# A change to a kernel

A Trainium2 kernel in raw Bass. Each change is traced through the code before it is run; then its result is given, and at the end why.

## The inputs

From the reference program:

~~~python
D_MODEL = 1024
BATCH = 1
SEQ = 1024
DEPTH = 1
DEC_BATCH = 1
DEC_SEQ = 64
PAST_LEN = 1024
CHUNK = 64
N_META = 16
HEAD_DIM = 64
A_HEADS = D_MODEL // HEAD_DIM
A_KV_HEADS = A_HEADS // 8
WINDOW = 128
WIN_CHUNKS = WINDOW // CHUNK
B_HEADS = D_MODEL // HEAD_DIM
B_KV_HEADS = 1
IDX_HEADS = 8
IDX_DIM = 64
TOPK_MAX = 256
Q_BLOCK = 128
INDEX_SCALE = (IDX_HEADS * IDX_DIM) ** -0.5
D_FF = 4 * D_MODEL
META_SLOTS = 2 * A_KV_HEADS + 2 * B_KV_HEADS
SPLIT_SIZES = (A_HEADS * HEAD_DIM, A_KV_HEADS * HEAD_DIM, A_KV_HEADS * HEAD_DIM,
               B_HEADS * HEAD_DIM, B_KV_HEADS * HEAD_DIM, B_KV_HEADS * HEAD_DIM,
               IDX_HEADS * IDX_DIM, IDX_DIM, IDX_HEADS, D_MODEL, D_MODEL)
D_IN = (A_HEADS + 2 * A_KV_HEADS + B_HEADS + 2 * B_KV_HEADS) * HEAD_DIM + IDX_HEADS * IDX_DIM + IDX_DIM + IDX_HEADS + 2 * D_MODEL
EPS = 1e-6
kernel_name = "hybrid_swa_sink_dsa_stream_step"
_drawn_inputs = setup_inputs
def setup_inputs(seed: int = 0) -> dict:
    key = jax.random.key(seed)
    ks = jax.random.split(key, 20)
    f32 = jnp.float32
    win = min(WINDOW, PAST_LEN)
    nrm = lambda k, shape, sc=1.0: jax.random.normal(k, shape, f32) * sc
    gain = lambda k: 1.0 + 0.05 * jax.random.normal(k, (DEPTH, D_MODEL), f32)
    return {
        "x_prompt": nrm(ks[0], (BATCH, SEQ, D_MODEL)),
        "x_sample": nrm(ks[1], (DEC_BATCH, DEC_SEQ, D_MODEL)),
        "cache_k_a": nrm(ks[2], (DEPTH, DEC_BATCH, win, A_KV_HEADS, HEAD_DIM)),
        "cache_v_a": nrm(ks[3], (DEPTH, DEC_BATCH, win, A_KV_HEADS, HEAD_DIM)),
        "cache_k_b": nrm(ks[4], (DEPTH, DEC_BATCH, PAST_LEN, B_KV_HEADS, HEAD_DIM)),
        "cache_v_b": nrm(ks[5], (DEPTH, DEC_BATCH, PAST_LEN, B_KV_HEADS, HEAD_DIM)),
        "cache_ki_b": nrm(ks[6], (DEPTH, DEC_BATCH, PAST_LEN, IDX_DIM)),
        "cache_meta": nrm(ks[7], (DEPTH, DEC_BATCH, N_META, META_SLOTS, HEAD_DIM)),
        "meta_tokens": nrm(ks[8], (N_META, D_MODEL)),
        "g_pre_mix": gain(ks[9]),
        "w_in": nrm(ks[10], (DEPTH, D_MODEL, D_IN), D_MODEL ** -0.5),
        "attn_sinks": nrm(ks[11], (DEPTH, A_HEADS), 0.5),
        "w_o": nrm(ks[12], (DEPTH, D_MODEL, D_MODEL), D_MODEL ** -0.5),
        "g_post_mix": gain(ks[13]),
        "g_pre_mlp": gain(ks[14]),
        "w_up": nrm(ks[15], (DEPTH, D_MODEL, D_FF), D_MODEL ** -0.5),
        "w_down": nrm(ks[16], (DEPTH, D_FF, D_MODEL), D_FF ** -0.5),
        "g_post_mlp": gain(ks[17]),
    }
def setup_inputs(seed=0):
    import zlib
    import numpy as np
    out = dict(_drawn_inputs(seed))
    spreads = {}
    factors = {'attn_sinks': 6.13}
    for name, (base, spread) in spreads.items():
        noise = np.random.default_rng([zlib.crc32(name.encode()), seed]).standard_normal(out[name].shape)
        drawn = base * np.exp(spread * noise) if base else spread * noise
        out[name] = __import__('jax').numpy.asarray(drawn.astype(out[name].dtype))
    for name, factor in factors.items():
        out[name] = (out[name] * factor).astype(out[name].dtype)
    return out
~~~

## The kernel

This version passes the check below. Parts that the changes do not touch are left out, as marked.

~~~python
from contextlib import ExitStack
import concourse.bass as bass
from concourse import mybir
F32 = mybir.dt.float32
F32R = mybir.dt.float32r
ALU = mybir.AluOpType
ACT = mybir.ActivationFunctionType
P = 128
D = 1024
KT = D // P
HD = 64
HEADS = 16
CHUNK = 64
N_PROMPT, N_SAMPLE, N_META = 1024, 64, 16
# ... lines 15 to 18 left out
PAST = 1024
WINDOW = 128
IDX_HEADS = 8
# ... lines 22 to 24 left out
RAW, STAGE, BANKS, SCORES = 4, 3, 4, 4
INDEX_SCALE = (IDX_HEADS * HD) ** -0.5
# ... lines 27 to 54 left out
def weight_signals(top, nc):
    sem = lambda n: top.enter_context(nc.semaphore(n))
    return {"loaded": [sem(f"p2_w_loaded{i}") for i in range(RAW)], "hi_done": sem("p2_w_hi_done"), "lo_done": sem("p2_w_lo_done")}
def load_weight_unit(act, ws, w_raw, w_in, n):
    ch, k = divmod(n, KT)
# ... lines 60 to 68 left out
def input_norm(nc, top, c, xT, b2, ws, ps, w_in, x_prompt, x_sample, meta_tokens, g_pre_mix):
    w_raw, w_hi, w_lo = b2["w_raw"], b2["w_hi"], b2["w_lo"]
    xT_hi, xT_lo = xT
    with ExitStack() as ctx:
        sb = lambda n, s, d=F32: ctx.enter_context(nc.sbuf_tensor(n, s, d))
        sem = lambda n: top.enter_context(nc.semaphore(n))
# ... lines 75 to 147 left out
                    act.activation(std[:n, t:t + 1], sum_sq[:n, t:t + 1], ACT.Sqrt, bias=c["eps"][:n, :],
                                   scale=1.0 / D).then_inc(std_ready, 1)
                    if t >= 1:
                        split_hi(t - 1)
                        first_weights_hi(t - 1)
                split_hi(TILES - 1)
            @block.vector
            def _(dve):
                for f in range(KT):
                    for half in range(2):
                        dve.memset(c["q_scale"][half * HD:(half + 1) * HD, f:f + 1], HD ** -0.5 / slope(2 * f + half))
                def split_lo(t):
                    for g in range(2):
                        dve.wait_ge(hi_done, 2 * t + g + 1)
                        n = tile_tokens(t)
                        src = ps[:, (2 * t + g) % 4, :].rearrange("p (k n) -> p k n", k=4)[:, :, 0:n]
                        dst = (slice(None), slice(4 * g, 4 * g + 4), toks(t))
                        dve.tensor_tensor(xT_lo[dst], src, xT_hi[dst].bitcast(F32), ALU.subtract).then_inc(lo_done, 1)
                for t in range(TILES):
                    n = tile_tokens(t)
                    dve.wait_ge(std_ready, t + 1)
                    dve.reciprocal(rstd_0[:n, t:t + 1], std[:n, t:t + 1]).then_inc(rstd_ready, 1)
                    dve.tensor_scalar(mean_sq[:n, t:t + 1], sum_sq[:n, t:t + 1], 1.0 / D, EPS, ALU.mult, ALU.add).then_inc(rstd_ready, 1)
                    dve.wait_ge(rstd_ready, 2 * t + 2)
                    refine_rstd(dve, refined, 3 * t, rstd[:n, t:t + 1], rstd_0[:n, t:t + 1], mean_sq[:n, t:t + 1],
                                newton[:n, t:t + 1])
                    if t == 0:
                        dve.wait_ge(gains_loaded, 16)
                    if t >= 2:
                        dve.wait_ge(transposed, 2 * t - 2)
                    dve.scalar_tensor_tensor(out=x_norm[:n, t % 2, :], in0=x_in[:n, t % 2, :], scalar=rstd[:n, t:t + 1],
                                             in1=gain[:n, :], op0=ALU.mult, op1=ALU.mult).then_inc(normed, 1)
                    if t >= 1:
                        split_lo(t - 1)
                split_lo(TILES - 1)
            @block.tensor
            def _(pe):
                pe.wait_ge(const_ready, 2)
                for t in range(TILES):
                    n = tile_tokens(t)
                    pe.wait_ge(normed, t + 1)
                    for g in range(2):
                        u = 2 * t + g
                        if u >= 4:
                            pe.wait_ge(lo_done, u - 3)
                        for k in range(4):
                            last = pe.transpose(ps[:, u % 4, k * P:k * P + n],
                                                x_norm[:n, t % 2, (4 * g + k) * P:(4 * g + k + 1) * P],
                                                c["ident"][:n, :n])
                        last.then_inc(transposed, 1)
TOKEN_MAJOR, GATE, FEATURE_MAJOR = "token-major", "gate", "feature-major"
CHUNKS = [(TOKEN_MAJOR, T_COLS)]
CHUNKS += [(FEATURE_MAJOR, [(QI, 512)])]
CHUNKS += [(FEATURE_MAJOR, [(QB + 512 * j, 512)]) for j in range(2)]
CHUNKS += [(FEATURE_MAJOR, [(QA + 512 * j, 512)]) for j in range(2)]
CHUNKS += [(GATE, [(GA + 512 * j, 512)]) for j in range(4)]
# ... lines 204 to 216 stand in the diff
def selection_buffers(ctx, nc):
    sb = lambda n, s, d=F32: ctx.enter_context(nc.sbuf_tensor(n, s, d))
    return {
        "score": sb("score", [P, SCORES, N_META + N_QUERY]),
        "top8": sb("top8", [P, 2, 8]),
        "dist": sb("dist", [P, N_PROMPT + P]),
    }
def weight_buffers(ctx, nc, weights):
    sb = lambda n, s, d=F32: ctx.enter_context(nc.sbuf_tensor(n, s, d))
    return {"w_raw": sb("w_raw", [P, RAW, 512]), "w_hi": sb("w_hi", [P, 2, KT, 512], F32R),
            "w_lo": weights[:].rearrange("p (a k n) -> p a k n", a=2, k=KT)}
def projection_buffers(ctx, nc):
    sb = lambda n, s, d=F32: ctx.enter_context(nc.sbuf_tensor(n, s, d))
    return {
        "stage": sb("stage", [P, STAGE, 512]),
        "w_idx": sb("w_idx", [P, TILES, IDX_HEADS]),
        "kp": sb("kp", [P, 2, N_PROMPT], F32R),
        "ks": sb("ks", [P, 2, N_QUERY], F32R),
        "rel": sb("rel", [P, 2, N_QUERY]),
        "q_raw": sb("q_raw", [P, IDX_HEADS, P]),
        "q_st": sb("q_st", [P, IDX_HEADS, P], F32R),
    }
def projection(nc, top, c, xT, b2, ws, sel, kv, raw, ps, w_in, caches, cache_ki_b, attn_sinks, t_scr, q_scr, gate_scr, dist_scr):
    xT_hi, xT_lo = xT
    N_CH = len(CHUNKS)
    cache_k_a, cache_v_a, cache_k_b, cache_v_b, cache_meta = caches
    sets = operand_sets(kv, raw)
    GROUPS = key_groups(sets)
    SLOT_BASE = [sum(g[2] for g in GROUPS[:j]) for j in range(len(GROUPS))]
    sem = lambda n: top.enter_context(nc.semaphore(n))
    w_raw, w_hi, w_lo, stage, w_idx, kp, ks, rel, q_raw, q_st = (
        b2[n] for n in ("w_raw", "w_hi", "w_lo", "stage", "w_idx", "kp", "ks", "rel", "q_raw", "q_st"))
    score, top8, dist = sel["score"], sel["top8"], sel["dist"]
    k_raw = rel[:].rearrange("p a b -> p (a b)").rearrange("p (j u d) -> p j u d", u=2, d=HD)
    ps_idx = ps[:, 5:8, :].rearrange("p b n -> p (b n)")
    w_loaded, w_hi_done, w_lo_done = ws["loaded"], ws["hi_done"], ws["lo_done"]
    group_done, group_out = sem("p2_group_done"), sem("p2_group_out")
    wi_copied = sem("p2_wi_copied")
    stored = [sem(f"p2_stored{i}") for i in range(STAGE)]
    k_loaded, k_turned, k_hi_done, k_lo_done = (sem(f"p2_k_{n}") for n in ("loaded", "turned", "hi_done", "lo_done"))
    q_loaded, q_hi_done, q_lo_done = sem("p2_q_loaded"), sem("p2_q_hi_done"), sem("p2_q_lo_done")
    idx_done, rel_done, weighted, added = sem("p2_idx_done"), sem("p2_rel_done"), sem("p2_weighted"), sem("p2_added")
    dist_iota, dist_ready = sem("p2_dist_iota"), sem("p2_dist_ready")
    first_masks = sem("p2_first_masks")
    select_step = [sem("p2_select_even"), sem("p2_select_odd")]
    mask_ready = sem("p2_mask_ready")
    mask_stored = [sem(f"p2_mask_stored{i}") for i in range(SCORES)]
    def stores(u):
        return 16 * (u // STAGE + 1)
    prompt_loaded, sample_loaded = sem("p3_prompt_loaded"), sem("p3_sample_loaded")
    PROMPT_LOADS, SAMPLE_LOADS = 3, 7
    kt_hi_done, kt_lo_done, kt_turned, kt_copied = (sem(f"p3_k_{n}") for n in ("hi_done", "lo_done", "turned", "copied"))
    v_hi_done, v_lo_done = sem("p3_v_hi_done"), sem("p3_v_lo_done")
    sinks_loaded, band_iota, band_step = sem("p3_sinks_loaded"), sem("p3_band_iota"), sem("p3_band_step")
    def set_loaded(eng, s):
        eng.wait_ge(prompt_loaded, 16 * PROMPT_LOADS)
        if sets[s][3]:
            eng.wait_ge(sample_loaded, 16 * SAMPLE_LOADS)
    MASKS = 2 + len(INDEX_TILES)
    def mask_slot(n):
        return (n + 2) % SCORES
    def slot_free(eng, n):
        if n >= SCORES:
# ... lines 280 to 286 stand in the diff
    K_GROUPS = [(0, 4, P, kp, 0), (4, 4, P, kp, 512), (8, 4, P, ks, 0), (12, 4, P, ks, 512), (16, 1, N_SAMPLE, ks, PAST)]
    with nc.Block() as block:
        @block.sync
        def _(sp):
            def store(ch, g):
                kind, segs = CHUNKS[ch]
                f, t0, n = groups_of(ch)[g]
                u = GROUP_BASE[ch] + g
                sp.wait_ge(group_out, u + 1)
                src = stage[:, u % STAGE, :]
                if kind == TOKEN_MAJOR:
                    sp.dma_start(t_scr[t0:t0 + n, :], src[:n, 0:T_WIDTH]).then_inc(stored[u % STAGE], 16)
                elif kind == GATE:
                    col = segs[0][0] - GA
                    sp.dma_start(gate_scr[t0:t0 + n, col:col + 512], src[:n, :]).then_inc(stored[u % STAGE], 16)
                else:
                    row = QT_ROW[segs[0][0]] + f * P
                    sp.dma_start(q_scr[row:row + P, t0:t0 + n], src[:, 0:n]).then_inc(stored[u % STAGE], 16)
            def all_stored(ch):
                for u in range(GROUP_BASE[ch + 1] - STAGE, GROUP_BASE[ch + 1]):
                    sp.wait_ge(stored[u % STAGE], stores(u))
            def load_q(i):
                t = INDEX_TILES[i]
                r = tile_rows(t)
                src = q_scr[2048:2560, t * P:t * P + r].rearrange("(h d) n -> d h n", d=HD)
                for half in range(2):
                    sp.dma_start(q_raw[half * HD:(half + 1) * HD, :, 0:r], src).then_inc(q_loaded, 16)
            def store_mask(n, t):
                sp.wait_ge(mask_ready, n + 1)
                w = N_META + keys_seen(t)
                sp.dma_start(dist_scr[t, 0:tile_rows(t), 0:w], score[:tile_rows(t), mask_slot(n), 0:w])\
                  .then_inc(mask_stored[mask_slot(n)], 16)
            store_mask(0, 0)
            store_mask(1, 1)
            mask_at, LATE_MASKS = {4: [0], 6: [1], 7: [2], 8: [3]}, [4, 5, 6]
# ... lines 322 to 328 stand in the diff
                if ch == 0:
                    all_stored(0)
                    for half in range(2):
                        sp.dma_start(k_raw[:, 0:8, half, :],
                                     t_scr[0:N_PROMPT, T_KI:T_KI + HD].rearrange("(j p) d -> p j d", p=P)).then_inc(k_loaded, 16)
                        sp.dma_start(k_raw[:, 8:16, half, :],
# ... lines 335 to 343 stand in the diff
            sp.wait_ge(group_done, GROUP_BASE[N_CH])
            sp.wait_ge(added, IDX_HEADS * len(INDEX_TILES))
            new = slice(N_PROMPT, N_QUERY)
            T_KV = T_KI
            for j in range(0, 8, 4):
                sp.dma_start(raw["p"][:, j:j + 4, :], t_scr[P * j:P * (j + 4), 0:T_KV].rearrange("(j p) d -> p j d", p=P))\
                  .then_inc(prompt_loaded, 16)
            sp.dma_start(raw["m"][:], t_scr[N_QUERY:N_TOK, 0:T_KV]).then_inc(prompt_loaded, 16)
            sp.dma_start(raw["n"][0:HD], t_scr[new, 0:T_KV]).then_inc(sample_loaded, 16)
            sp.dma_start(raw["n"][HD:P], t_scr[new, 0:T_KV]).then_inc(sample_loaded, 16)
            sp.dma_start(raw["cm"][:], cache_meta[0, 0].rearrange("m s d -> m (s d)")).then_inc(sample_loaded, 16)
            for i, cache in enumerate((cache_k_a, cache_v_a)):
                sp.dma_start(raw["ca"][:, i, :], cache[0, 0].rearrange("n h d -> n (h d)")).then_inc(sample_loaded, 16)
            for i, cache in enumerate((cache_k_b, cache_v_b)):
                sp.dma_start(raw["cb"][:, i], cache[0, 0, :, 0, :].rearrange("(j p) d -> p j d", p=P)).then_inc(sample_loaded, 16)
            sp.dma_start(kv["sinks"][:], attn_sinks[0:1, :].to_broadcast([P, HEADS])).then_inc(sinks_loaded, 16)
            for i in LATE_MASKS:
                store_mask(i + 2, INDEX_TILES[i])
            for n in range(MASKS - SCORES, MASKS):
                sp.wait_ge(mask_stored[mask_slot(n)], 16 * (n // SCORES + 1))
        @block.scalar
        def _(act):
            def split_hi(n):
                ch, k = divmod(n, KT)
                w = unit_cols(ch)
                act.wait_ge(w_loaded[n % RAW], weight_loads(n))
                if ch >= 2:
                    act.wait_ge(group_done, GROUP_BASE[ch - 1])
                act.activation(w_hi[:, ch % 2, k, 0:w], w_raw[:, n % RAW, 0:w], ACT.Copy).then_inc(w_hi_done, 1)
                if n + RAW - 1 < N_CH * KT and n >= 1:
                    load_weight_unit(act, ws, w_raw, w_in, n + RAW - 1)
            def evacuate(ch, g):
                kind, segs = CHUNKS[ch]
                f, t0, n = groups_of(ch)[g]
                u = GROUP_BASE[ch] + g
                act.wait_ge(group_done, u + 1)
                if u >= STAGE:
                    act.wait_ge(stored[u % STAGE], stores(u - STAGE))
                dst = stage[:, u % STAGE, :]
                bank = ps[:, u % BANKS, :]
                if kind == TOKEN_MAJOR:
                    t = t0 // P
                    act.activation(w_idx[:n, t, :], bank[:n, T_WI:T_WI + IDX_HEADS], ACT.Copy, scale=INDEX_SCALE)\
                       .then_inc(wi_copied, 1)
                    act.activation(dst[:n, 0:T_WIDTH], bank[:n, 0:T_WIDTH], ACT.Copy).then_inc(group_out, 1)
                elif kind == GATE:
                    act.activation(dst[:n, :], bank[:n, :], ACT.Sigmoid).then_inc(group_out, 1)
                elif segs[0][0] == QI:
                    act.activation(dst[:, 0:n], bank[:, 0:n], ACT.Copy).then_inc(group_out, 1)
                else:
                    pair = (QT_ROW[segs[0][0]] % D) // P + f
                    act.activation(dst[:, 0:n], bank[:, 0:n], ACT.Copy,
                                   scale=c["q_scale"][:, pair:pair + 1]).then_inc(group_out, 1)
            def keys_hi(j):
                _, tiles, n, dst, col = K_GROUPS[j]
                act.wait_ge(k_turned, j + 1)
                act.activation(dst[:, 0, col:col + tiles * n], ps[:, 4, 0:tiles * n], ACT.Copy).then_inc(k_hi_done, 1)
            def queries_hi(i):
                r = tile_rows(INDEX_TILES[i])
                act.wait_ge(q_loaded, 32 * (i + 1))
                if i >= 1:
                    act.wait_ge(idx_done, IDX_HEADS * i)
                act.activation(q_st[:, :, 0:r], q_raw[:, :, 0:r], ACT.Copy).then_inc(q_hi_done, 1)
            def relu(i, h):
                n, r = keys_seen(INDEX_TILES[i]), tile_rows(INDEX_TILES[i])
                v = IDX_HEADS * i + h
                act.wait_ge(idx_done, v + 1)
                if v >= 2:
                    act.wait_ge(added, v - 1)
                act.activation(rel[:r, v % 2, 0:n], ps_idx[:r, 0:n], ACT.Relu).then_inc(rel_done, 1)
                if i == 0:
                    return
                act.wait_ge(rel_done, v + 1)
                act.activation(rel[:r, v % 2, 0:n], rel[:r, v % 2, 0:n], ACT.Copy,
                               scale=w_idx[:r, INDEX_TILES[i], h:h + 1]).then_inc(weighted, 1)
            for n in range(KT, KT + RAW - 1):
# ... lines 420 to 433 stand in the diff
            for j, group in enumerate(GROUPS):
                s, first, n, rows, _ = group
                set_loaded(act, s)
                act.activation(raw["k_twice_hi"][0:rows, SLOT_BASE[j]:SLOT_BASE[j] + n], key_source(sets, group), ACT.Copy)\
                   .then_inc(kt_hi_done, 1)
            for s in range(len(sets)):
                for rows, slot, n, src in value_parts(sets, s):
                    act.activation(sets[s][1][rows, slot:slot + n, 0:HD], src, ACT.Copy).then_inc(v_hi_done, 1)
            for j, (s, first, n, rows, col) in enumerate(GROUPS):
                act.wait_ge(kt_turned, j + 1)
                act.activation(sets[s][0][:, :, col:col + n * rows], ps[:, 2 * (j % 4):2 * (j % 4) + 2, 0:n * rows], ACT.Copy)\
                   .then_inc(kt_copied, 1)
        @block.gpsimd
        def _(pool):
            def split_lo(n):
                ch, k = divmod(n, KT)
                w = unit_cols(ch)
                pool.wait_ge(w_hi_done, n + 1)
# ... lines 452 to 466 stand in the diff
                t = INDEX_TILES[i]
                n, r = keys_seen(t), tile_rows(t)
                v = IDX_HEADS * i + h
                pool.wait_ge(weighted, v + 1 - IDX_HEADS)
                pool.wait_ge(w_lo_done, KT * (i + INDEX_CHUNK + 1) + min(h + 2, KT))
                pool.wait_ge(q_lo_done, i + 1)
                out = score[:r, mask_slot(i + 2), N_META:N_META + n]
                if h == 0:
                    slot_free(pool, i + 2)
                    pool.tensor_copy(out, rel[:r, v % 2, 0:n]).then_inc(added, 1)
                else:
                    pool.wait_ge(added, v)
                    pool.tensor_tensor(out, out, rel[:r, v % 2, 0:n], ALU.add).then_inc(added, 1)
            pool.iota(dist[:], pattern=[[-1, N_PROMPT + P]], base=N_PROMPT, channel_multiplier=1,
# ... lines 481 to 491 stand in the diff
            for j, group in enumerate(GROUPS):
                s, first, n, rows, _ = group
                set_loaded(pool, s)
                pool.wait_ge(kt_hi_done, j + 1)
                at = (slice(0, rows), slice(SLOT_BASE[j], SLOT_BASE[j] + n))
                pool.tensor_tensor(raw["k_twice_lo"][at], key_source(sets, group), raw["k_twice_hi"][at].bitcast(F32),
                                   ALU.subtract).then_inc(kt_lo_done, 1)
            parts, shifted = 0, False
            for s in range(len(sets)):
                for rows, slot, n, src in value_parts(sets, s):
                    parts += 1
                    pool.wait_ge(v_hi_done, parts)
                    if rows.start or shifted:
                        pool.wait_ge(v_lo_done, parts - 1)
                    shifted = rows.start > 0
                    pool.tensor_tensor(sets[s][1][rows, slot:slot + n, HD:P], src,
                                       sets[s][1][rows, slot:slot + n, 0:HD].bitcast(F32), ALU.subtract).then_inc(v_lo_done, 1)
            pool.wait_ge(v_lo_done, parts)
            pool.iota(kv["dist_a"][:, N_META:], pattern=[[-1, 2 * P]], base=P, channel_multiplier=1,
                      allow_small_or_imprecise_dtypes=True).then_inc(band_iota, 1)
        @block.vector
        def _(dve):
            dve.wait_ge(dist_iota, 1)
            dve.scalar_tensor_tensor(out=dist[:], in0=dist[:], scalar=-1.0, in1=dist[:], op0=ALU.mult,
                                     op1=ALU.max).then_inc(dist_ready, 1)
            dve.memset(score[:, :, 0:N_META], 0.0).then_inc(dist_ready, 1)
            dve.wait_ge(dist_ready, 2)
            for t in range(2):
                n = keys_seen(t)
                dve.tensor_copy(score[:, mask_slot(t), N_META:N_META + n], dist[:, N_PROMPT - t * P:N_PROMPT - t * P + n]).then_inc(first_masks, 1)
                dve.wait_ge(first_masks, t + 1)
                dve.memset(score[0:CHUNK, mask_slot(t), N_META + n - CHUNK:N_META + n], FAR).then_inc(mask_ready, 1)
            for j, (_, tiles, n, dst, col) in enumerate(K_GROUPS):
                dve.wait_ge(k_hi_done, j + 1)
                dve.tensor_tensor(dst[:, 1, col:col + tiles * n], ps[:, 4, 0:tiles * n],
                                  dst[:, 0, col:col + tiles * n].bitcast(F32), ALU.subtract).then_inc(k_lo_done, 1)
            steps = [0, 0]
            def ready(i):
                t = INDEX_TILES[i]
                n, r, slot = keys_seen(t), tile_rows(t), mask_slot(i + 2)
                work = score[:r, slot, N_META:N_META + n]
                if i == 0:
                    dve.wait_ge(wi_copied, TILES)
                    for h in range(IDX_HEADS):
                        dve.wait_ge(rel_done, h + 1)
                        if h == 0:
                            dve.tensor_scalar(work, rel[:r, h % 2, 0:n], w_idx[:r, t, h:h + 1], None, ALU.mult).then_inc(added, 1)
                        else:
                            dve.wait_ge(added, h)
                            dve.scalar_tensor_tensor(out=work, in0=rel[:r, h % 2, 0:n], scalar=w_idx[:r, t, h:h + 1], in1=work,
                                                     op0=ALU.mult, op1=ALU.add).then_inc(added, 1)
                dve.wait_ge(added, IDX_HEADS * (i + 1))
                if t < SAMPLE_TILE:
                    dve.memset(score[0:CHUNK, slot, N_META + n - CHUNK:N_META + n], UNSEEN).then_inc(select_step[i % 2], 1)
                    steps[i % 2] += 1
                return work
            def finish(i, work):
                t = INDEX_TILES[i]
# ... lines 550 to 558 left out
            while len(first) < len(INDEX_TILES):
                first.append(first[-2] + ROUNDS)
            works = {}
            for at in range(first[-1] + ROUNDS):
                live = [i for i in range(len(INDEX_TILES)) if first[i] <= at < first[i] + ROUNDS]
# ... lines 564 to 566 left out
                for i in live:
                    if steps[i % 2]:
                        dve.wait_ge(select_step[i % 2], steps[i % 2])
                    dve.max(top8[:tile_rows(INDEX_TILES[i]), i % 2], works[i]).then_inc(select_step[i % 2], 1)
                    steps[i % 2] += 1
                for i in live:
                    dve.wait_ge(select_step[i % 2], steps[i % 2])
                    dve.match_replace(works[i], top8[:tile_rows(INDEX_TILES[i]), i % 2], works[i], TAKEN)\
# ... lines 575 to 587 left out
            dve.memset(da[:, 0:N_META], 0.0).then_inc(band_step, 1)
            dve.memset(da0[:, 0:N_META], 0.0).then_inc(band_step, 1)
            dve.wait_ge(band_step, 3)
            dve.memset(da[0:CHUNK, N_META + 3 * CHUNK:N_META + 4 * CHUNK], FAR).then_inc(band_step, 1)
            dve.memset(da[CHUNK:P, N_META:N_META + CHUNK], FAR).then_inc(band_step, 1)
            dve.wait_ge(sinks_loaded, 16)
            for h in range(HEADS):
                dve.tensor_scalar(kv["sinks_scaled"][:, h:h + 1], sinks[:, h:h + 1], 1.0 / slope(h), None, ALU.mult)
            dve.wait_ge(band_step, 5)
            dve.tensor_copy(da0[:, N_META:], da[:, N_META + P:])
        @block.tensor
        def _(pe):
            def group(ch, g):
                kind = CHUNKS[ch][0]
                f, t0, n = groups_of(ch)[g]
                u = GROUP_BASE[ch] + g
                if u >= BANKS:
                    pe.wait_ge(group_out, u - BANKS + 1)
                for k in range(KT):
                    x_hi, x_lo = xT_hi[:, k, t0:t0 + n], xT_lo[:, k, t0:t0 + n]
                    if kind == FEATURE_MAJOR:
                        wh, wl = w_hi[:, ch % 2, k, f * P:(f + 1) * P], w_lo[:, ch % 2, k, f * P:(f + 1) * P]
                        out, terms = ps[:, u % BANKS, 0:n], ((wh, x_hi), (wh, x_lo), (wl, x_hi))
                    else:
                        w = unit_cols(ch)
                        wh, wl = w_hi[:, ch % 2, k, 0:w], w_lo[:, ch % 2, k, 0:w]
                        out, terms = ps[:n, u % BANKS, 0:w], ((x_hi, wh), (x_hi, wl), (x_lo, wh))
                    for j, (a, b) in enumerate(terms):
                        last = pe.matmul(out, a, b, start=(k == 0 and j == 0), stop=(k == KT - 1 and j == 2))
                last.then_inc(group_done, 1)
            def turn_keys(j):
                first, tiles, n, _, _ = K_GROUPS[j]
                if j == 0:
                    pe.wait_ge(k_loaded, 16 * 6)
                if j >= 1:
                    pe.wait_ge(k_lo_done, j)
                for a in range(tiles):
                    last = pe.transpose(ps[:, 4, a * n:(a + 1) * n],
                                        k_raw[:n, first + a, :, :].rearrange("p u d -> p (u d)"), c["ident"][:n, :n])
                last.then_inc(k_turned, 1)
            def index_scores(i, h):
                t = INDEX_TILES[i]
                n, r = keys_seen(t), tile_rows(t)
                v = IDX_HEADS * i + h
                if h == 0:
                    pe.wait_ge(q_lo_done, i + 1)
                if i == 0 and h == 0:
                    pe.wait_ge(k_lo_done, len(K_GROUPS))
                if v >= 1:
                    pe.wait_ge(rel_done, v)
                keys = kp if t < SAMPLE_TILE else ks
                for n0 in range(0, n, 512):
                    n1 = min(n, n0 + 512)
                    for part in range(2):
                        last = pe.matmul(ps_idx[:r, n0:n1], q_st[:, h, 0:r], keys[:, part, n0:n1],
                                         start=(part == 0), stop=(part == 1))
                last.then_inc(idx_done, 1)
            for ch in range(N_CH):
                pe.wait_ge(w_lo_done, KT * (ch + 1))
# ... lines 647 to 654 stand in the diff
            pe.wait_ge(group_out, GROUP_BASE[N_CH])
            for j, (s, first, n, rows, _) in enumerate(GROUPS):
                if j >= 4:
                    pe.wait_ge(kt_copied, j - 3)
                for part, (keys, split) in enumerate(((raw["k_twice_hi"], kt_hi_done), (raw["k_twice_lo"], kt_lo_done))):
                    pe.wait_ge(split, j + 1)
                    for a in range(n):
                        src = keys[0:rows, SLOT_BASE[j] + a].rearrange("p t d -> p (t d)")
                        last = pe.transpose(ps[:, 2 * (j % 4) + part, a * rows:(a + 1) * rows],
                                            src.bitcast(F32) if part == 0 else src, c["ident"][0:rows, 0:rows])
                last.then_inc(kt_turned, 1)
def band_width(t):
    return P if t == 0 else (2 * P if t < SAMPLE_TILE else WINDOW + N_SAMPLE)
def key_columns(branch, t):
    return N_META + (band_width(t) if branch == 0 else keys_seen(t))
def key_tiles(branch, t):
    w = key_columns(branch, t)
    tiles = [(0, N_META, 0)]
    if branch == 0 and t == SAMPLE_TILE:
        return tiles + [(N_META, P, 1), (w - P, P, 2)]
    if branch == 0:
        return tiles + [(N_META + P * j, P, t + j + 1 - (t > 0)) for j in range(band_width(t) // P)]
    if t == SAMPLE_TILE:
        return tiles + [(N_META + P * j, P, j + 1) for j in range(8)] + [(w - P, P, 9)]
    return tiles + [(N_META + P * j, P, j + 1) for j in range(t + 1)]
KV_COPIES = 13
def operand_buffers(ctx, nc):
    sb = lambda n, s, d=F32: ctx.enter_context(nc.sbuf_tensor(n, s, d))
    T_KV = T_KI
    return {
        "p": sb("raw_p", [P, 8, T_KV]),
        "m": sb("raw_m", [N_META, T_KV]),
        "cm": sb("raw_cm", [N_META, T_KV]),
        "n": sb("raw_n", [P, T_KV]),
        "ca": sb("raw_ca", [P, 2, 2 * HD]),
        "cb": sb("raw_cb", [P, 2, 8, HD]),
        "k_twice_hi": sb("k_twice_hi", [P, 43, 2, HD], F32R),
        "k_twice_lo": sb("k_twice_lo", [P, 43, 2, HD]),
    }
def operand_sets(kv, raw):
    sets = []
    def add_set(k, v, tiles, k_col, v_col, cached=None):
        cols = (slice(k_col, k_col + HD), slice(v_col, v_col + HD))
        if cached is None:
            sets.append((k, v, tiles, None, [(raw["m"][:, q], raw["p"][:, :, q], None) for q in cols]))
        else:
            sets.append((k, v, tiles, N_SAMPLE, [(raw["cm"][:, q], cached[i], raw["n"][:, q]) for i, q in enumerate(cols)]))
    for g in range(2):
        add_set(kv["k_a_p"][:, g], kv["v_a_p"][:, g], 8, T_KA + HD * g, T_VA + HD * g)
    add_set(kv["k_b_p"][:], kv["v_b_p"][:], 8, T_KB, T_VB)
    for g in range(2):
        add_set(kv["k_a_s"][:, g], kv["v_a_s"][:, g], 1, T_KA + HD * g, T_VA + HD * g,
                [raw["ca"][:, i:i + 1, HD * g:HD * (g + 1)] for i in range(2)])
    add_set(kv["k_b_s"][:], kv["v_b_s"][:], 8, T_KB, T_VB, [raw["cb"][:, i] for i in range(2)])
    return sets
def key_groups(sets):
# ... lines 711 to 735 left out
def attention(nc, top, c, ps, kv, wo_raw, wo_loaded, w_o, q_scr, gate_scr, dist_scr, merged_scr, t_scr, caches, outs):
    with ExitStack() as ctx:
        sb = lambda n, s, d=F32: ctx.enter_context(nc.sbuf_tensor(n, s, d))
        sem = lambda n: top.enter_context(nc.semaphore(n))
# ... lines 740 to 760 left out
        q_loaded, q_hi_done, q_lo_done = sem("p3_q_loaded"), sem("p3_q_hi_done"), sem("p3_q_lo_done")
# ... lines 762 to 802 left out
        with nc.Block() as block:
            @block.sync
            def _(sp):
                def load_q(s):
                    t, branch = SECTIONS[s]
                    r = tile_rows(t)
                    if s >= 1:
                        sp.wait_ge(q_lo_done, s)
                    src = q_scr[branch * D:(branch + 1) * D, t * P:t * P + r].rearrange("(h d) n -> d h n", d=HD)
                    for half in range(2):
                        sp.dma_start(q_raw[half * HD:(half + 1) * HD, :, 0:r], src).then_inc(q_loaded, 16)
# ... lines 814 to 825 left out
                load_q(0)
                load_dist(0)
                load_gates(0)
                copy = lambda dst, src: sp.dma_start(dst, src).then_inc(kv["stored"], 16)
# ... lines 830 to 844 left out
                for s, (t, branch) in enumerate(SECTIONS):
                    if s + 1 < len(SECTIONS):
                        load_q(s + 1)
# ... lines 848 to 856 left out
                sp.wait_ge(kv["stored"], 16 * KV_COPIES)
                sp.wait_ge(wo_loaded, 16 * KT)
            @block.gpsimd
            def _(pool):
                def split_queries(s):
# ... lines 862 to 869 left out
                    pool.tensor_tensor(st, q_raw[HD:, :, 0:r], st.bitcast(F32), ALU.subtract).then_inc(q_lo_done, 1)
                    pool.wait_ge(q_lo_done, s + 1)
# ... lines 872 to 1006 left out
            def _(pe):
                def score(u):
                    t, branch = section(u)
                    r, h, s = tile_rows(t), u % HEADS, u // HEADS
                    if h == 0:
                        pe.wait_ge(q_lo_done, s + 1)
# ... lines 1013 to 1078 left out
def attention_buffers(ctx, top, nc):
    sb = lambda n, s, d=F32: ctx.enter_context(nc.sbuf_tensor(n, s, d))
    return {
        "stored": top.enter_context(nc.semaphore("p3_kv_stored")),
# ... lines 1083 to 1090 left out
def output_mix(nc, top, c, x2T, ps, weights, wo_raw, merged_scr, x_prompt, x_sample, g_post_mix, g_pre_mlp, x1_scr):
# ... lines 1092 to 1094 left out
    with ExitStack() as ctx:
        sb = lambda n, s, d=F32: ctx.enter_context(nc.sbuf_tensor(n, s, d))
        sem = lambda n: top.enter_context(nc.semaphore(n))
# ... lines 1098 to 1302 left out
def mlp(nc, top, c, x2T, ps, weights, w_up, w_down, g_post_mlp, x1_scr, y_prompt, y_sample):
# ... lines 1304 to 1308 left out
    UP_GROUPS = [(f, t0, n) for f in range(FT) for t0, n in TOK_BLOCKS]
# ... lines 1310 to 1313 left out
    with ExitStack() as ctx:
        sb = lambda n, s, d=F32: ctx.enter_context(nc.sbuf_tensor(n, s, d))
        sem = lambda n: top.enter_context(nc.semaphore(n))
# ... lines 1317 to 1335 left out
        down_done, added, cleared = sem("p5_down_done"), sem("p5_added"), sem("p5_cleared")
# ... lines 1337 to 1343 left out
        with nc.Block() as block:
# ... lines 1345 to 1403 left out
            def _(act):
# ... lines 1405 to 1410 left out
                def chunk(j, first=False):
                    for g in range(N_UP + 1):
# ... lines 1413 to 1426 left out
                        if g >= 1:
                            f, t0, n = UP_GROUPS[g - 1]
                            act.wait_ge(squared_done, j * N_UP + g)
                            act.activation(hid_hi[:, f, t0:t0 + n], hidden[:, (g - 1) % 2, 0:n], ACT.Copy).then_inc(hid_hi_done, 1)
# ... lines 1431 to 1435 left out
                for t in range(TILES):
                    r = tile_rows(t)
                    act.wait_ge(added, (N_CH - 1) * N_DOWN + 2 * t + 2)
# ... lines 1439 to 1443 left out
            def _(dve):
                def square_hidden(j):
                    for g in range(N_UP + 1):
# ... lines 1447 to 1450 left out
                        if g >= 1:
                            f, t0, n = UP_GROUPS[g - 1]
                            dve.wait_ge(hid_hi_done, j * N_UP + g)
                            dve.tensor_tensor(hid_lo[:, f, t0:t0 + n], hidden[:, (g - 1) % 2, 0:n],
                                              hid_hi[:, f, t0:t0 + n].bitcast(F32), ALU.subtract).then_inc(hid_lo_done, 1)
                def add_down(j, g):
# ... lines 1457 to 1460 left out
                    dve.tensor_tensor(out, out, ps[:r, UP_BANKS + g % DOWN_BANKS, :], ALU.add).then_inc(added, 1)
# ... lines 1462 to 1473 left out
                with dve.Fori(0, N_CH - 1) as j:
                    dve.wait_ge(added, j * N_DOWN)
# ... lines 1476 to 1478 left out
                dve.wait_ge(added, (N_CH - 1) * N_DOWN)
# ... lines 1480 to 1489 left out
            def _(pe):
                def chunk(j, first=False):
                    pe.wait_ge(up_lo_done, (j + 1) * KT)
                    for g, (f, t0, n) in enumerate(UP_GROUPS):
# ... lines 1494 to 1498 left out
                        for k in range(KT):
                            x_hi, x_lo = x2T_hi[:, k, t0:t0 + n], x2T_lo[:, k, t0:t0 + n]
# ... lines 1501 to 1505 left out
                    for g, (t, half) in enumerate(DOWN_GROUPS):
                        r = tile_rows(t)
                        block_of = max(b for b, (t0, n) in enumerate(TOK_BLOCKS) if t0 < t * P + r)
                        if half == 0:
                            pe.wait_ge(hid_lo_done, j * N_UP + (len(TOK_BLOCKS) * (FT - 1) + block_of + 1))
                        if g >= DOWN_BANKS:
                            pe.wait_ge(added, j * N_DOWN + (g - DOWN_BANKS + 1))
                        elif not first:
                            pe.wait_ge(added, (j - 1) * N_DOWN + (N_DOWN - DOWN_BANKS + g + 1))
# ... lines 1515 to 1524 left out
def streaming_step(nc, a, o):
    scratch = lambda name, shape: nc.dram_tensor(name, shape, F32).ap()
    t_scr = scratch("t_scr", (N_TOK, T_WIDTH))
    q_scr = scratch("q_scr", (2 * D + IDX_HEADS * HD, N_QUERY))
# ... lines 1529 to 1583 left out
~~~

## The check

Each version is built for the chip and then run in the instruction-level simulator with its race detector on. The run must end, and the outputs must be finite and agree with the reference within bounds. A version can fail by a data race, a semaphore race, a deadlock, NaN or inf, wrong values, a read of memory that it has not written, or a refusal by the build. The simulator fills memory that was never written with NaN and refuses most reads of bytes that still belong to an earlier tile.

## Change 1, to the kernel above

~~~diff
--- before.py
+++ after.py
@@ -204,13 +204,14 @@
 QT_ROW = {QA: 0, QA + 512: 512, QB: 1024, QB + 512: 1536, QI: 2048}
 TOK_BLOCKS = [(0, 364), (364, 362), (726, 362)]
 INDEX_TILES = [8, 7, 6, 5, 4, 3, 2]
-INDEX_CHUNK = 2
+INDEX_CHUNK = 1
+KEYS_AT, QUERIES_AT = 3, 6
 def keys_seen(t):
     return P * (t + 1) if t < SAMPLE_TILE else PAST + N_SAMPLE
 def groups_of(c):
     kind = CHUNKS[c][0]
     if kind == FEATURE_MAJOR:
-        return [(f, t0, n) for f in range(4) for t0, n in TOK_BLOCKS]
+        return [(f, t0, n) for t0, n in reversed(TOK_BLOCKS) for f in range(4)]
     rows = tile_tokens if kind == TOKEN_MAJOR else tile_rows
     return [(None, t * P, rows(t)) for t in range(TILES)]
 GROUP_BASE = [sum(len(groups_of(i)) for i in range(c)) for c in range(len(CHUNKS) + 1)]
@@ -280,7 +281,7 @@
             eng.wait_ge(mask_stored[mask_slot(n)], 16 * (n // SCORES))
     def index_groups(i):
         if i == 0:
-            return {g: [2 * (g - 3), 2 * (g - 3) + 1] for g in range(3, 7)}
+            return {g: [2 * (g - 8), 2 * (g - 8) + 1] for g in range(8, 12)}
         return {g: [g - 1] for g in range(1, IDX_HEADS + 1)}
     def unit_cols(ch):
         return sum(n for _, n in CHUNKS[ch][1])
@@ -322,7 +323,11 @@
             for ch in range(N_CH):
                 for g in range(len(groups_of(ch))):
                     store(ch, g)
-                    if INDEX_CHUNK <= ch < INDEX_CHUNK + len(INDEX_TILES) - 1 and g == 3:
+                    if ch == INDEX_CHUNK and g == 3:
+                        for u in range(GROUP_BASE[ch] + 4 - STAGE, GROUP_BASE[ch] + 4):
+                            sp.wait_ge(stored[u % STAGE], stores(u))
+                        load_q(0)
+                    if INDEX_CHUNK < ch < INDEX_CHUNK + len(INDEX_TILES) - 1 and g == 3:
                         i = ch - INDEX_CHUNK + 1
                         sp.wait_ge(q_lo_done, i)
                         load_q(i)
@@ -335,9 +340,10 @@
                                      cache_ki_b[0, 0].rearrange("(j p) d -> p j d", p=P)).then_inc(k_loaded, 16)
                         sp.dma_start(k_raw[0:N_SAMPLE, 16, half, :],
                                      t_scr[N_PROMPT:N_QUERY, T_KI:T_KI + HD]).then_inc(k_loaded, 16)
-                if ch == 1:
-                    all_stored(1)
-                    load_q(0)
+                if ch == INDEX_CHUNK:
+                    all_stored(ch)
+                    sp.wait_ge(q_lo_done, 1)
+                    load_q(1)
                 for i in mask_at.get(ch, []):
                     store_mask(i + 2, INDEX_TILES[i])
             all_stored(N_CH - 1)
@@ -420,14 +426,16 @@
                 load_weight_unit(act, ws, w_raw, w_in, n)
             for ch in range(N_CH):
                 i = ch - INDEX_CHUNK
-                if 0 <= i < len(INDEX_TILES):
+                if 1 <= i < len(INDEX_TILES):
                     queries_hi(i)
                 for g in range(len(groups_of(ch))):
                     evacuate(ch, g)
                     if g < KT and ch + 1 < N_CH:
                         split_hi((ch + 1) * KT + g)
-                    if ch == 1 and 1 <= g <= len(K_GROUPS):
-                        keys_hi(g - 1)
+                    if ch == INDEX_CHUNK and 0 <= g - KEYS_AT < len(K_GROUPS):
+                        keys_hi(g - KEYS_AT)
+                    if ch == INDEX_CHUNK and g == QUERIES_AT:
+                        queries_hi(0)
                     if 0 <= i < len(INDEX_TILES):
                         for h in index_groups(i).get(g, []):
                             relu(i, h)
@@ -452,15 +460,16 @@
                 i = ch - 1 - INDEX_CHUNK
                 if 1 <= i < len(INDEX_TILES):
                     pool.wait_ge(added, IDX_HEADS * i + max(k - 1, 0))
-                if 0 <= i < len(INDEX_TILES):
+                if 1 <= i < len(INDEX_TILES) or (i == 0 and k > QUERIES_AT):
                     pool.wait_ge(q_lo_done, i + 1)
                 pool.tensor_tensor(w_lo[:, ch % 2, k, 0:w], w_raw[:, n % RAW, 0:w], w_hi[:, ch % 2, k, 0:w].bitcast(F32),
                                    ALU.subtract).then_inc(w_lo_done, 1)
             def queries_lo(i):
                 r = tile_rows(INDEX_TILES[i])
                 pool.wait_ge(q_hi_done, i + 1)
-                pool.wait_ge(w_lo_done, KT * (i + INDEX_CHUNK + 1))
-                pool.wait_ge(added, IDX_HEADS * i)
+                pool.wait_ge(w_lo_done, KT * (i + INDEX_CHUNK + 1) + (QUERIES_AT + 1 if i == 0 else 0))
+                if i >= 1:
+                    pool.wait_ge(added, IDX_HEADS * i)
                 pool.tensor_tensor(q_st[HD:, :, 0:r], q_raw[HD:, :, 0:r], q_st[HD:, :, 0:r].bitcast(F32),
                                    ALU.subtract).then_inc(q_lo_done, 1)
             def add_head(i, h):
@@ -481,11 +490,13 @@
                       allow_small_or_imprecise_dtypes=True).then_inc(dist_iota, 1)
             for ch in range(N_CH):
                 i = ch - INDEX_CHUNK
-                if 0 <= i < len(INDEX_TILES):
+                if 1 <= i < len(INDEX_TILES):
                     queries_lo(i)
                 for g in range(IDX_HEADS + 1):
                     if g < KT and ch + 1 < N_CH:
                         split_lo((ch + 1) * KT + g)
+                    if i == 0 and g == QUERIES_AT:
+                        queries_lo(0)
                     if 1 <= i < len(INDEX_TILES) and 1 <= g:
                         add_head(i, g - 1)
             set_loaded(pool, 0)
@@ -647,8 +658,8 @@
                 i = ch - INDEX_CHUNK
                 for g in range(len(groups_of(ch))):
                     group(ch, g)
-                    if ch == 1 and 1 <= g <= len(K_GROUPS):
-                        turn_keys(g - 1)
+                    if ch == INDEX_CHUNK and 0 <= g - KEYS_AT < len(K_GROUPS):
+                        turn_keys(g - KEYS_AT)
                     if 0 <= i < len(INDEX_TILES):
                         for h in index_groups(i).get(g, []):
                             index_scores(i, h)
~~~

### Trace

**Step 1. Hunks in order.**
- `INDEX_CHUNK` goes 2 to 1. `KEYS_AT, QUERIES_AT = 3, 6` are new. Feature-major groups now run token block outer (block 726 first) and `f` inner.
- `index_groups(0)` moves from groups 3..6 to groups 8..11.
- SP issues `load_q(0)` inside chunk 1 after store 3, and the range for later `load_q(i)` shifts.
- SP at the end of chunk 1 waits `q_lo_done` 1 and issues `load_q(1)`.
- Scalar: `keys_hi` at groups 3..7, `queries_hi(0)` at group 6.
- Pool: waits in `split_lo` and `queries_lo` change, and `queries_lo(0)` moves to g = 6.
- PE: `turn_keys` at groups 3..7.
- `mask_at`, `slot_free`, `relu` and `add_head` are not edited, but they work with the moved index.

**Step 2. Chunk numbering.** `CHUNKS` is 0 token-major, 1 QI, 2-3 QB, 4-5 QA, 6-9 gate. With 9 tiles, the group counts are 9, then 12 for each of chunks 1-5, then 9 each. `GROUP_BASE` is 0, 9, 21, 33, 45, 57, 69, 78 and so on. Index tile `i` now runs in chunk `i + 1`: i = 0 in chunk 1, i = 5 in chunk 6, i = 6 in chunk 7.

**Step 3. Does the early `load_q(0)` read finished rows?** Tile 8 is tokens 1024..1087, inside block (726, 362). Groups 0..3 of chunk 1 are that block for f = 0..3, which is all 512 rows. The waits cover u = 10, 11, 12. Here u = 9 and u = 12 share `stored[0]`, and `stores(12)` = 16·5 = 80 needs the increments of u = 0, 3, 6, 9 and 12. Since 80 is the full sum, every share of u = 9 has landed. The Trainium skill's page on DMA says only the full count shows that data landed, and that is what is awaited. The read is ordered.

**Step 4. Later query loads.** `load_q(1)` follows `all_stored(ch)` and `sp.wait_ge(q_lo_done, 1)`. Chunks 2..6 give `load_q(2)`..`load_q(6)`, each after `q_lo_done` i. Pool's `queries_lo(i-1)` waits `q_hi_done` i, so both readers of `q_raw` are finished. Every tile is loaded once.

**Step 5. Keys in chunk 1.** PE runs `turn_keys(0)` after group 3 and waits `k_loaded` 96. SP issues those six loads after chunk 0's stores, which do not depend on chunk 1. Scalar runs `keys_hi(j)` at group j + 3, after PE has issued `turn_keys(j)`. DVE's `k_lo_done` releases the next. All use bank 4; projections use banks 0..3 and scores 5..7. `k_raw` aliases `rel`, but `relu(0, 0)` waits `idx_done` 1, and `index_scores(0, 0)` waits `k_lo_done` 5, after the last transpose. No overlap remains.

**Step 6. Queries in chunk 1.** At group 6 Scalar has issued `split_hi(22)` and `queries_hi(0)`, the latter waiting `q_loaded` 32. SP needs only stores through u = 12, which Scalar has evacuated. Pool at g = 6 has done `split_lo(22)`, so `w_lo_done` reaches 8·2 + 7 = 23, equal to the new wait. `split_lo(23)` has k = 7 > 6 and waits `q_lo_done` 1, just issued. PE then scores at groups 8..11, heads 0..7. DVE raises `added` to 8 in `ready(0)`. Chunk 1 completes.

**Step 7. Do the score slots free in time, now that the index is a chunk earlier?** `mask_slot(n)` = (n + 2) % 4. Masks 0 and 1 use slots 2 and 3. Tile i is mask i + 2:

- i = 0: n = 2, slot 0
- i = 1: n = 3, slot 1
- i = 2: n = 4, slot 2
- i = 3: n = 5, slot 3
- i = 4: n = 6, slot 0
- i = 5: n = 7, slot 1
- i = 6: n = 8, slot 2

`slot_free` waits `mask_stored[mask_slot(n)]` at 16·(n // 4) for n ≥ 4. SP's stores remain `mask_at = {4: [0], 6: [1], 7: [2], 8: [3]}`, each after all stores of that chunk.

- i = 2, chunk 3: slot 2 needs 16, from `store_mask(0, 0)` before the loop. Closed.
- i = 3, chunk 4: slot 3 needs 16, from `store_mask(1, 1)`. Closed.
- i = 4, chunk 5: slot 0 needs 16, from mask 2, stored after chunk 4. SP reaches that while chunk 5 runs. It also needs `mask_ready` 3 from `finish(0)`; the start list `first` is partly left out, but nothing printed makes that wait on chunk 5.
- i = 5, chunk 6: slot 1 needs 16, whose first source is mask 3 (i = 1), stored after **chunk 6** itself.

**Step 8. Is that last case a cycle or a mere delay?** Can SP finish chunk 6's stores without Pool's `add_head(5, 0)`?

SP reaches `store_mask(3, ...)` only after `store(6, 0)` to `store(6, 8)`, the last waiting `group_out` for u = 77, value 78. Scalar produces those in `evacuate(6, g)`, with `relu(5, g - 1)` between them.

- g = 1: `relu(5, 0)`, v = 40, waits `added` 39. Tile 4 supplies up to 40. Passes.
- g = 2: `relu(5, 1)`, v = 41, waits `added` 40. Passes.
- g = 3: `relu(5, 2)`, v = 42, waits `added` 41.

The 41st increment is Pool's `add_head(5, 0)`, at Pool chunk 6, g = 1. With h = 0 it calls `slot_free(pool, 7)` before its `tensor_copy`, waiting `mask_stored[1]` ≥ 16. DVE adds to `added` only for i = 0, so nobody else supplies it.

Scalar therefore stops at g = 3, having evacuated groups 0..3 of chunk 6, and `group_out` stays at 69 + 4 = 73. SP waits for 74 in `store(6, 4)`. It cannot reach `store_mask(3, ...)`, so `mask_stored[1]` stays 0, and Pool waits for 16. The circle is Scalar on Pool, Pool on SP, SP on Scalar.

**Step 9. Another route out?** `mask_stored[1]` is incremented only by `store_mask` with n ≡ 3 mod 4, that is n = 3 and n = 7; n = 7 is i = 5, in `LATE_MASKS`, after the loop. No earlier source exists. With `INDEX_CHUNK` at 2, tile 5 ran in chunk 7, after the store placed behind chunk 6, so the old schedule had no such circle. Tile 6 in chunk 7 has the same shape: slot 2 needs 32, and mask 4 is stored after chunk 7.

**Step 10. Anything met before chunk 6?** The remaining waits agree. `add_head` expects 8·(i + 2) + min(h + 2, 8), which matches Pool's count at g = h + 1. `queries_hi(1)` waits `idx_done` 8 and `q_loaded` 64, both supplied during or after chunk 1. New operands keep the same engines and memories. No unordered access turned up in chunks 1 to 5.

**Step 11. Weighing.** The circle of steps 7 and 8 does not depend on timing, and every line of it is printed. The earlier moved accesses close on their waits. The forecast is that the run stops in chunk 6, with Scalar, Pool and SP waiting on one another.

Verdict before the run: it deadlocks (chance of passing: 3 in 100).

### Result

The version deadlocked.

~~~text
DeadlockException: Deadlock detected!
simulate(): machine quiescent with 53 timeline(s) still parked — deadlock:
  core 0 I-1485: parked on SemWait { wait: SyncWait { sync_type: semaphore, id: 106, ant_name: Some("p2_w_lo_done"), wait_mode: sem_ge_imm, wait_value: Some(59), wait_reg: None }, receive_overhead_ns: 4 }
  core 0 I-2208: parked on SemWait { wait: SyncWait { sync_type: semaphore, id: 145, ant_name: Some("p2_mask_stored1"), wait_mode: sem_ge_imm, wait_value: Some(16), wait_reg: None }, receive_overhead_ns: 35 }
  core 0 I-3128: parked on SemWait { wait: SyncWait { sync_type: semaphore, id: 137, ant_name: Some("p2_added"), wait_mode: sem_ge_imm, wait_value: Some(48), wait_reg: None }, receive_overhead_ns: 7 }
[cut]
~~~

## Trying a fix

Steps 8 and 9 found it. `p2_mask_stored1` at 16 is Pool's `slot_free` for tile 5; `p2_added` at 48 is DVE's `ready(5)`; `p2_w_lo_done` at 59 is likely Scalar's weight load. The message is cut. `mask_at` must move one chunk earlier with `INDEX_CHUNK`, curing tile 6 too.

~~~diff
--- before.py
+++ after.py
@@ -320,5 +320,5 @@
             store_mask(0, 0)
             store_mask(1, 1)
-            mask_at, LATE_MASKS = {4: [0], 6: [1], 7: [2], 8: [3]}, [4, 5, 6]
+            mask_at, LATE_MASKS = {3: [0], 5: [1], 6: [2], 7: [3]}, [4, 5, 6]
             for ch in range(N_CH):
                 for g in range(len(groups_of(ch))):
~~~

Mask 3 now leaves after chunk 5, before tile 5 needs slot 1 in chunk 6; mask 4 leaves after chunk 6, before tile 6 needs slot 2. Every store keeps its old distance in chunks from its tile, so SP's `mask_ready` waits should close as before. Per-slot counts and order stay the same. The risk is a fault in chunks 7 to 9, which the failed run never finished, or in the left-out DVE schedule. Chance of passing: 85 in 100.

The patched version passed the check.

The pass confirms the new placement in the simulator; the patched version was not run on a chip. The patch cures the fault and gives up nothing of the change. "`mask_at` must move" claims too much: only `6: [1]` and `7: [2]` sat too late. "Every store keeps its old distance" is false for `LATE_MASKS`, whose stores stayed behind the loop. Scalar's weight load was guessed from left-out lines.

## Why change 1 failed

The rule comes from the code: a slot's releasing store must be issued before SP needs any output that waits for the slot's reuse. `slot_free` reads the count from the mask number, while `mask_at` fixes the store by chunk number, and the change moved only the tiles. Before it, `INDEX_CHUNK = 2` kept each `mask_at` store that a tile waits for behind a chunk earlier than that tile's own.

A chip would hang too (not run): the waits are real semaphore waits, and the Trainium skill's page "Debugging Trainium Hangs" names unsatisfiable semaphore waits as a cause.

The trace in hindsight. The forecast was right, and steps 7 and 8 decided it.

Step 8 likely names the wrong Scalar wait: "g = 3: `relu(5, 2)`, v = 42, waits `added` 41" comes after `split_hi(59)`, whose load of unit 62 likely parks Scalar first, with Pool's low-split count at 58. That wait is in left-out lines. Group 3, 73 and 74 recount correctly, and the circle keeps the same three engines.

Steps 3, 6 and 10 recount: 80, 23, 64. Step 9's second circle, tile 6 on slot 2 needing 32, is absent from the patched version, where mask 4's store stands behind chunk 6. The failing run settles step 7's doubt over tile 4: Pool got past it.

To carry over. When a change moves work between stages around a ring of buffer slots, list each reuse beside the stage after which its releasing store is issued; in its own queue the store must not sit behind a wait that can end only after that reuse.
